# A change to a kernel

A Trainium2 kernel in Tile. Each change is traced through the code before it is run; then its result is given, and at the end why.

## The inputs

From the reference program:

~~~python
D_MODEL = 1024
BATCH = 1
SEQ = 2048
DEPTH = 1
PLE_DIM = 256
MLA_HEADS = 4
QK_NOPE_DIM = 128
QK_ROPE_DIM = 64
QK_HEAD_DIM = QK_NOPE_DIM + QK_ROPE_DIM
V_HEAD_DIM = 128
Q_LORA_RANK = 256
KV_LORA_RANK = 128
ROPE_THETA = 10000.0
MLA_WIDTH = MLA_HEADS * V_HEAD_DIM
Q_BLOCK = 128
MLSTM_HEADS = 4
MLSTM_HEAD_DIM = 128
MLSTM_WIDTH = MLSTM_HEADS * MLSTM_HEAD_DIM
CONV_WIDTH = 4
CHUNK = 64
D_MIX = MLA_WIDTH + MLSTM_WIDTH
IN_SIZES = (Q_LORA_RANK, KV_LORA_RANK, QK_ROPE_DIM, MLSTM_WIDTH, MLSTM_WIDTH, MLSTM_WIDTH, MLSTM_WIDTH, MLSTM_HEADS, MLSTM_HEADS)
D_IN = sum(IN_SIZES)
D_FF = ((8 * D_MODEL + 3 * 256 - 1) // (3 * 256)) * 256
EPS = 1e-6
kernel_name = "hymba_mla_mlstm_layer"
_drawn_inputs = setup_inputs
def setup_inputs(seed: int = 0) -> dict:
    key = jax.random.key(seed)
    ks = jax.random.split(key, 26)
    f32 = jnp.float32
    def nrm(k, shape, scale):
        return jax.random.normal(k, shape, f32) * scale
    def gain(k, shape):
        return 1.0 + 0.05 * jax.random.normal(k, shape, f32)
    L = DEPTH
    x = nrm(ks[0], (BATCH, SEQ, D_MODEL), 1.0)
    p = nrm(ks[1], (DEPTH, BATCH, SEQ, PLE_DIM), 1.0)
    offset = jax.random.randint(ks[2], (BATCH, 1), 0, 1024, dtype=jnp.int32)
    positions = (offset + jnp.arange(SEQ, dtype=jnp.int32)[None, :]).astype(jnp.int32)
    return {
        "x": x,
        "p": p,
        "positions": positions,
        "attn_pre_norm": gain(ks[3], (L, D_MODEL)),
        "attn_post_norm": gain(ks[4], (L, D_MODEL)),
        "w_in": nrm(ks[5], (L, D_MODEL, D_IN), D_MODEL ** -0.5),
        "q_norm": gain(ks[6], (L, Q_LORA_RANK)),
        "kv_norm": gain(ks[7], (L, KV_LORA_RANK)),
        "w_uq": nrm(ks[8], (L, Q_LORA_RANK, MLA_HEADS * QK_HEAD_DIM), Q_LORA_RANK ** -0.5),
        "w_ukv": nrm(ks[9], (L, KV_LORA_RANK, MLA_HEADS * (QK_NOPE_DIM + V_HEAD_DIM)), KV_LORA_RANK ** -0.5),
        "conv_w": nrm(ks[10], (L, CONV_WIDTH, 2 * MLSTM_WIDTH), CONV_WIDTH ** -0.5),
        "conv_b": nrm(ks[11], (L, 2 * MLSTM_WIDTH), 0.02),
        "gate_bias_i": nrm(ks[12], (L, MLSTM_HEADS), 0.1),
        "gate_bias_f": 3.0 + nrm(ks[13], (L, MLSTM_HEADS), 0.5),
        "mlstm_norm": gain(ks[14], (L, MLSTM_WIDTH)),
        "w_out": nrm(ks[15], (L, D_MIX, D_MODEL), D_MIX ** -0.5),
        "ffn_pre_norm": gain(ks[16], (L, D_MODEL)),
        "ffn_post_norm": gain(ks[17], (L, D_MODEL)),
        "w_gate": nrm(ks[18], (L, D_MODEL, D_FF), D_MODEL ** -0.5),
        "w_up": nrm(ks[19], (L, D_MODEL, D_FF), D_MODEL ** -0.5),
        "w_down": nrm(ks[20], (L, D_FF, D_MODEL), D_FF ** -0.5),
        "w_ple_proj": nrm(ks[21], (L, PLE_DIM, D_MODEL), PLE_DIM ** -0.5),
        "w_ple_gate": nrm(ks[22], (L, D_MODEL, D_MODEL), D_MODEL ** -0.5),
    }
def setup_inputs(seed=0):
    import zlib
    import numpy as np
    out = dict(_drawn_inputs(seed))
    spreads = {}
    factors = {'q_norm': 7.204,
     'kv_norm': 4.168,
     'conv_b': 28.607,
     'gate_bias_i': 200.0,
     'gate_bias_f': 30.832,
     'mlstm_norm': 8.0}
    for name, (base, spread) in spreads.items():
        noise = np.random.default_rng([zlib.crc32(name.encode()), seed]).standard_normal(out[name].shape)
        drawn = base * np.exp(spread * noise) if base else spread * noise
        out[name] = __import__('jax').numpy.asarray(drawn.astype(out[name].dtype))
    for name, factor in factors.items():
        out[name] = (out[name] * factor).astype(out[name].dtype)
    return out
~~~

## The kernel

This version passes the check below. Parts that the changes do not touch are left out, as marked.

~~~python
import math
from contextlib import ExitStack
import concourse.bass as bass
import concourse.tile as tile
from concourse import mybir
F32 = mybir.dt.float32
F32R = mybir.dt.float32r
I32 = mybir.dt.int32
AF = mybir.ActivationFunctionType
ALU = mybir.AluOpType
AX = mybir.AxisListType
PSUM = bass.MemoryType.PSUM
DRAM = bass.MemoryType.DRAM
P = 128
D = 1024
T = 2048
TB = 512
NB = T // TB
KD = D // P
# ... lines 20 to 22 left out
H = 4
# ... lines 24 to 29 left out
def two_pi_parts():
    import numpy as np
    from fractions import Fraction
    pi = Fraction("3.14159265358979323846264338327950288419716939937510582097494459")
    rest, parts = 2 * pi, []
    for _ in range(6):
        e = math.floor(math.log2(float(rest)))
        step = Fraction(2) ** (e - 10)
        part = (rest // step) * step
        parts.append(float(part))
        rest -= part
    return parts
# ... lines 42 to 48 stand in the diff
    def setup(self):
        nc, a = self.nc, self.a
        c = self.const = self.pool(self.ctx, "const")
        self.dram = self.pool(self.ctx, "dram", space=DRAM)
        def const(name, shape):
            t = c.tile(shape, F32, name=name)
            nc.scalar.dma_start(out=t, in_=a[name])
            return t
        self.vecs = const("vecs", [P, 48])
        self.ident = const("ident", [P, P])
        nc.vector.tensor_scalar(self.vecs[:, 8:10], self.vecs[:, 8:10], QK_SCALE, None, ALU.mult)
        self.convp = const("convp", [P, 40])
        self.ones = c.tile([P, P], F32, name="ones")
        nc.vector.memset(self.ones, 1.0)
        R = H * T // P
        self.cols = c.tile([P, 3, R], F32, name="g_cols")
        self.dec = c.tile([P, R], F32, name="g_dec")
        self.rmean = {}
        for n in (1024, 256, 128):
            self.rmean[n] = c.tile([P, 1], F32, name=f"rmean{n}")
# ... lines 69 to 75 stand in the diff
        self.so = [dt([H, P, 2 * TB], F32, name=f"so{i}") for i in range(2)]
        self.q_n = [dt([H, P, TB], F32, name=f"q_n{b}") for b in range(NB)]
        self.k_n = [dt([H, P, TB], F32, name=f"k_n{b}") for b in range(NB)]
        self.v_n = [dt([4, P, H * P], F32, name=f"v_n{b}") for b in range(NB)]
        self.q_r = [dt([2, P, TB], F32, name=f"q_r{b}") for b in range(NB)]
        self.k_r = [dt([64, TB], F32, name=f"k_r{b}") for b in range(NB)]
        self.mix = [dt([2 * H, P, TB], F32, name=f"mix{b}") for b in range(NB)]
        self.y1 = [dt([KD, P, TB], F32, name=f"y1_{b}") for b in range(NB)]
        self.h1 = [dt([KD, P, TB], F32, name=f"h1_{b}") for b in range(NB)]
# ... lines 85 to 91 stand in the diff
    def split(self, src, hi, lo, hi_eng="act", lo_eng="dve"):
        if hi_eng == "act":
            self.nc.scalar.copy(out=hi, in_=src)
        else:
            self.nc.vector.tensor_copy(out=hi, in_=src)
        self.tt(lo_eng, lo, src, hi.bitcast(F32), ALU.subtract)
    def mm3(self, out, w, x, start, stop):
        mm = self.nc.tensor.matmul
        mm(out, w[0], x[0], start=start, stop=False)
        mm(out, w[0], x[1], start=False, stop=False)
        mm(out, w[1], x[0], start=False, stop=stop)
    def rsqrt(self, pool, name, m, shape):
        v = self.nc.vector
        y = pool.tile(shape, F32, name=name + "_y", bufs=2)
        b = pool.tile(shape, F32, name=name + "_b", bufs=2)
        v.tensor_scalar(y.bitcast(I32), m.bitcast(I32), -0.5, MAGIC_RSQRT, ALU.mult, ALU.add)
        for _ in range(3):
            v.tensor_tensor(b, y, y, ALU.mult)
            v.scalar_tensor_tensor(b, b, -0.5, m, ALU.mult, ALU.mult)
            v.scalar_tensor_tensor(y, b, 1.5, y, ALU.add, ALU.mult)
        return y
    def rms_begin(self, pool, acc, n, name="nrm"):
        nc = self.nc
        st = self.aux()
        for j in range(4):
            nc.tensor.matmul(st[:, j:j + 1], acc[:, j * P:(j + 1) * P], self.rmean[n], start=True, stop=True)
# ... lines 118 to 142 stand in the diff
        return self.psx.tile([P, TB], F32, name="psx")
    def square_sum(self, acc, src, first, eng="pool"):
        nc, g = self.nc, self.g
        if first:
            nc.scalar.activation(out=acc, in_=src, func=AF.Square)
            return
        sq = g.tile([P, TB], F32, name="sq", bufs=self.sq_bufs)
        nc.scalar.activation(out=sq, in_=src, func=AF.Square)
        self.tt(eng, acc, acc, sq, ALU.add)
    def acc_tile(self):
        return self.g.tile([P, TB], F32, name="acc", bufs=self.acc_bufs)
    def load(self, src):
        t = self.g.tile([P, TB], F32, name="ld", bufs=self.ld_bufs)
        self.nc.sync.dma_start(out=t, in_=src)
        return t
    def x_pair(self, src, lo_eng="dve"):
        g = self.g
        hi = g.tile([P, TB], F32R, name="xh", bufs=28)
        lo = g.tile([P, TB], F32R, name="xl", bufs=28)
        self.split(src, hi, lo, "act", lo_eng)
        return hi, lo
    def w_pair(self, src, n=TB, lo_eng="dve"):
        g = self.g
        hi = g.tile([P, TB], F32R, name="wh", bufs=self.w_bufs)
        lo = g.tile([P, TB], F32R, name="wl", bufs=self.w_bufs)
        self.split(src[:, :n], hi[:, :n], lo[:, :n], "act", lo_eng)
        return hi, lo
    def w_load(self, src, n=TB):
        t = self.g.tile([P, TB], F32, name="wr", bufs=self.wr_bufs)
        self.nc.sync.dma_start(out=t[:, :n], in_=src)
        return t
    def x_ops(self, get):
        g, tt = self.g, self.tt
        ops = [[] for _ in range(7)]
# ... lines 177 to 184 stand in the diff
            ops[1].append(self.x_pair(t2, "pool"))
            ops[2].append(self.x_pair(b21, "pool"))
            tt("dve", b12, b22, b12, ALU.subtract)
            ops[3].append(self.x_pair(b12, "dve"))
            ops[4].append(self.x_pair(t1, "pool"))
            tt("dve", b21, t2, b21, ALU.subtract)
            ops[5].append(self.x_pair(b21, "dve"))
            ops[6].append(self.x_pair(b22, "pool"))
        return ops
    def w_ops(self, w1, w2):
        g, tt = self.g, self.tt
# ... lines 196 to 202 stand in the diff
        tt("dve", s2, s1, a11, ALU.subtract)
        o1 = self.w_pair(s2)
        o2 = self.w_pair(a12, lo_eng="pool")
        tt("pool", a21, a11, a21, ALU.subtract)
        o3 = self.w_pair(a21)
        o4 = self.w_pair(s1)
        o5 = self.w_pair(a22, lo_eng="pool")
        tt("dve", a12, a12, s2, ALU.subtract)
        o6 = self.w_pair(a12)
        return [o0, o1, o2, o3, o4, o5, o6]
    def strassen(self, xo, pairs, emit):
        nc, g, tt = self.nc, self.g, self.tt
        def ct():
            return g.tile([P, TB], F32, name="ct", bufs=self.ct_bufs)
        def prod(ps, w, x, kk, start, stop):
            s = slice(kk * P, (kk + 1) * P)
            self.mm3(ps, (w[0][:, s], w[1][:, s]), x[kk], start, stop)
        n = len(pairs)
        for j, (w1, w2) in enumerate(pairs):
            wo = self.w_ops(w1, w2)
            ps = [self.bank() for _ in range(7)]
            if j in (0, n - 1):
# ... lines 225 to 237 stand in the diff
            c1, u2, c2, u3, c5, c22 = (ct() for _ in range(6))
            nc.scalar.copy(out=c1, in_=p1)
            tt("dve", u2, p6, c1, ALU.add)
            nc.scalar.copy(out=c2, in_=p2)
            tt("pool", c1, c2, c1, ALU.add)
            emit(j, 0, 0, c1)
            tt("dve", u3, p7, u2, ALU.add)
            nc.scalar.copy(out=c5, in_=p5)
            tt("dve", c22, p5, u3, ALU.add)
            emit(j, 1, 1, c22)
            tt("dve", u3, u3, p4, ALU.subtract)
            emit(j, 1, 0, u3)
            tt("pool", u2, c5, u2, ALU.add)
            tt("dve", u2, p3, u2, ALU.add)
            emit(j, 0, 1, u2)
    def phase1(self):
        nc, a, V = self.nc, self.a, self.vecs
        st = ExitStack()
        with st:
            g = self.g = self.pool(st, "inp")
# ... lines 258 to 334 stand in the diff
                rot = []
                for i in range(2):
                    ps = self.bank()
                    for k in range(2):
# ... lines 339 to 345 stand in the diff
                    cs, sn = self.angles(b)
                    for z, (x, y, op) in enumerate(((0, 1, ALU.subtract), (1, 0, ALU.add))):
                        t1 = g.tile([P, TB], F32, name="ct", bufs=self.ct_bufs)
                        t2 = g.tile([P, TB], F32, name="ct", bufs=self.ct_bufs)
                        nc.vector.tensor_tensor(t1, rot[x], cs, ALU.mult)
                        nc.vector.tensor_tensor(t2, rot[y], sn, ALU.mult)
                        nc.gpsimd.tensor_tensor(t1, t1, t2, op)
                        nc.sync.dma_start(out=self.q_r[b][z], in_=t1)
                    self.rope_key(b, cs, sn)
    def angles(self, b):
        out = []
        for z in range(2):
            t = self.g.tile([P, TB], F32, name="ld", bufs=self.ld_bufs)
            for j in range(4):
                self.nc.sync.dma_start(out=t[32 * j:32 * j + 32, :], in_=self.cs[z, 32 * b:32 * b + 32, :])
            out.append(t)
        return out
    def rope_key(self, b, cs, sn):
        nc = self.nc
        tok = slice(b * TB, (b + 1) * TB)
        kc, ks = (self.g.tile([P, TB], F32, name="ld", bufs=self.ld_bufs) for _ in range(2))
        nc.sync.dma_start(out=kc[0:64], in_=self.kg[0:64, tok])
        nc.sync.dma_start(out=ks[0:32], in_=self.kg[32:64, tok])
        nc.sync.dma_start(out=ks[32:64], in_=self.kg[0:32, tok])
        nc.vector.tensor_tensor(kc[0:64], kc[0:64], cs[0:64], ALU.mult)
        nc.gpsimd.tensor_tensor(ks[0:64], ks[0:64], sn[0:64], ALU.mult)
# ... lines 372 to 410 stand in the diff
                    raws[i] = [g.tile([P, T2 + 3], F32, name="raw", bufs=2), 0]
                    raw = raws[i][0]
                    if tb == 0:
                        nc.gpsimd.memset(raw[:, 0:3], 0.0)
                    else:
                        nc.gpsimd.tensor_copy(out=raw[:, 0:3], in_=halo[:, i, :])
                raw = raws[i][0]
                nc.scalar.copy(out=raw[:, 3 + t * TB:3 + (t + 1) * TB], in_=c)
                raws[i][1] += 1
                if raws[i][1] == 2:
                    nc.gpsimd.tensor_copy(out=new_halo[:, i, :], in_=raw[:, T2:T2 + 3])
                    cw = self.convp[:, 5 * i:5 * i + 5]
                    for o in (0, TB):
                        cv = g.tile([P, TB], F32, name="cv", bufs=1)
                        nc.scalar.activation(out=cv, in_=raw[:, o:o + TB], func=AF.Identity,
                                             scale=cw[:, 0:1], bias=cw[:, 4:5])
                        for k in range(1, 4):
                            nc.vector.scalar_tensor_tensor(cv, raw[:, o + k:o + k + TB], cw[:, k:k + 1], cv,
                                                           ALU.mult, ALU.add)
                        nc.scalar.activation(out=cv, in_=cv, func=AF.Silu)
                        nc.sync.dma_start(out=self.qk[tb][i, :, o:o + TB], in_=cv)
            elif i < 16:
                nc.sync.dma_start(out=self.vT[tb][i - 12, :, t * TB:(t + 1) * TB], in_=c)
            else:
                h = i - 16
                nc.scalar.activation(out=c, in_=c, func=AF.Sigmoid)
                nc.gpsimd.tensor_tensor(c, c, V[:, 11 + h:12 + h].broadcast_to([P, TB]), ALU.mult)
# ... lines 438 to 487 stand in the diff
        with st:
            mp = self.mp = self.pool(st, "mlstm")
            self.psM = self.pool(st, "psM", bufs=2, space=PSUM)
            self.psO = self.pool(st, "psO", bufs=1, space=PSUM)
            self.psS = self.pool(st, "psS", bufs=3, space=PSUM)
            self.psT = self.pool(st, "psT", bufs=2, space=PSUM)
            self.Cst = mp.tile([P, H, 130], F32, name="Cst", bufs=2)
            nc.vector.memset(self.Cst, 0.0)
            self.mask2 = mp.tile([P, P], F32, name="mask2")
            nc.sync.dma_start(out=self.mask2, in_=a["mask_sl"])
            self.vaug = []
            for i in range(3):
                t = mp.tile([P, H, 130], F32, name=f"vaug{i}")
                nc.gpsimd.memset(t[:, :, 128:130], 1.0)
                self.vaug.append(t)
            self.attention(st)
    def gates(self):
# ... lines 505 to 507 left out
        R = H * NC
        def g(name, shape=(R, P)):
            return gp.tile(list(shape), F32, name="g_" + name, bufs=1)
        rows = []
        for _ in range(2):
            x = gp.tile([P, 4, P], F32, name="ct", bufs=self.ct_bufs)
# ... lines 514 to 516 left out
        self.rd = self.dram.tile([2, R, P], F32, name="g_rd")
        i16, f16 = rows[0:2]
        nc.sync.dma_start(out=i16, in_=self.kg[64:68].rearrange("h (c l) -> (h c) l", l=P))
        nc.sync.dma_start(out=f16, in_=self.kg[68:72].rearrange("h (c l) -> (h c) l", l=P))
        v.tensor_scalar(i16, i16, gb[:, 0:1], None, ALU.add)
        v.tensor_scalar(f16, f16, gb[:, 1:2], None, ALU.add)
        t, e = rows[2:4]
        v.scalar_tensor_tensor(t, f16, -1.0, f16, ALU.mult, ALU.max)
        act(out=e, in_=t, func=AF.Exp, scale=-1.0)
# ... lines 526 to 566 left out
    def mlstm(self, gi):
# ... lines 568 to 572 left out
        def bank():
            return self.psM.tile([P, TB], F32, name="ps_m")
# ... lines 575 to 582 left out
        for cc in range(2):
            c = 2 * gi + cc
            cs = slice(cc * P, (cc + 1) * P)
# ... lines 586 to 611 left out
            for hh in range(2):
                hs = (2 * hh, 2 * hh + 1)
                kv = bank().rearrange("p (a x) -> p a x", a=2)
# ... lines 615 to 642 left out
        for cc in range(2):
            cs = slice(cc * P, (cc + 1) * P)
# ... lines 645 to 649 left out
    def attention(self, st):
# ... lines 651 to 664 left out
        for h in range(H):
            self.kn, self.vn = [], []
            for qb in range(NB):
                self.kn.append(self.fetch(self.k_n[qb][h], "kn", 6))
                self.vn.append(self.fetch(self.v_n[qb][:, :, h * P:(h + 1) * P].rearrange("t p d -> p t d"), "vn", 6))
                if h == 0:
                    raw = ap.tile([P, TB], F32, name="araw", bufs=3)
                    for z in range(2):
                        nc.sync.dma_start(out=raw[64 * z:64 * z + 64], in_=self.k_r[qb])
                    hi, lo = (ap.tile([P, TB], F32R, name=f"kr{s}_{qb}") for s in range(2))
# ... lines 675 to 679 left out
    def fetch(self, src, name, bufs):
        ap = self.ap
        raw = ap.tile([P, TB], F32, name="araw", bufs=3)
# ... lines 683 to 686 left out
        hi = ap.tile([P, TB], F32R, name=name + "h", bufs=bufs)
        lo = ap.tile([P, TB], F32R, name=name + "l", bufs=bufs)
        self.split(raw, hi, lo, "act", "pool")
        return hi, lo
    def attend(self, h, qb):
# ... lines 692 to 695 left out
        raw = ap.tile([P, TB], F32, name="araw", bufs=3)
# ... lines 697 to 699 left out
        nc.scalar.copy(out=qr, in_=raw)
# ... lines 701 to 705 left out
        for j in range(4):
            qs = slice(j * P, (j + 1) * P)
            for c in range(nch):
                diag = c == qb
# ... lines 710 to 730 left out
        else:
            rs = ap.tile([P, 4], F32, name="rs", bufs=2)
# ... lines 733 to 739 left out
            v.tensor_tensor(fac, fac, rs.unsqueeze(2).broadcast_to([P, 4, nch]), ALU.mult)
        for c in range(nch):
            for j in range(4):
# ... lines 743 to 746 left out
                else:
                    nc.gpsimd.tensor_tensor(sl, sl, fac[:, j, c:c + 1].broadcast_to([P, w]), ALU.mult)
        o_ps = self.psO.tile([P, TB], F32, name="ps_o")
        nkt = 4 * qb + 4
        for kt in range(nkt):
            j0 = max(0, kt - 4 * qb)
            t_ps = self.psT.tile([P, TB], F32, name="ps_t")
            kc = slice((kt % 4) * P, (kt % 4 + 1) * P)
            for j in range(j0, 4):
                nc.tensor.transpose(t_ps[:, j * P:(j + 1) * P], pt[j, kt // 4][:, kc], self.ident)
            c0 = j0 * P
# ... lines 758 to 760 left out
            else:
                th = ap.tile([P, TB], F32R, name="pth", bufs=3)
                tl = ap.tile([P, TB], F32R, name="ptl", bufs=3)
                ph, pl = th[:, c0:], tl[:, c0:]
                a0, b0 = c0, 0
            nc.scalar.copy(out=ph[:, b0:], in_=t_ps[:, c0:])
            v.tensor_tensor(pl[:, b0:], t_ps[:, c0:], ph[:, b0:].bitcast(F32), ALU.subtract)
            vk = (vn[kt // 4][0][:, kc], vn[kt // 4][1][:, kc])
            self.mm3(o_ps[:, a0:], vk, (ph, pl), kt == 0, kt == nkt - 1)
        o = ap.tile([P, TB], F32, name="ao", bufs=2)
        nc.scalar.copy(out=o, in_=o_ps)
        nc.sync.dma_start(out=self.mix[qb][h], in_=o)
    def phase3(self):
        nc, a, V = self.nc, self.a, self.vecs
        st = ExitStack()
        with st:
            g = self.g = self.pool(st, "ffn")
# ... lines 778 to 784 stand in the diff
                for t in range(2):
                    accs[2 * tb + t] = self.acc_tile()
                seen = set()
                def emit(j, n, t, c):
                    b = 2 * tb + t
                    nc.sync.dma_start(out=dst[b][2 * j + n], in_=c)
                    self.square_sum(accs[b], c, b not in seen)
                    seen.add(b)
                self.strassen(xo, [(w[2 * j], w[2 * j + 1]) for j in range(nt // 2)], emit)
            acc1 = {}
            def first_norm(b, r):
                acc = self.acc_tile()
                for n in range(KD):
                    y = self.load(self.y1[b][n])
                    x = self.load(a["xT"][n, :, b * TB:(b + 1) * TB])
                    nc.vector.scalar_tensor_tensor(y, y, V[:, 16 + n:17 + n], r, ALU.mult, ALU.mult)
                    nc.vector.tensor_tensor(y, y, x, ALU.add)
                    nc.sync.dma_start(out=self.h1[b][n], in_=y)
                    self.square_sum(acc, y, n == 0)
                if b < 2:
                    self.later.append(lambda: rf.__setitem__(b, self.rms_begin(g, acc, 1024, f"rf{b}")))
                else:
                    self.rms_later(acc, 1024, lambda r: make_f(b, r))
            def make_f(b, r):
                for n in range(KD):
                    x = self.load(self.h1[b][n])
                    nc.vector.scalar_tensor_tensor(x, x, V[:, 24 + n:25 + n], r, ALU.mult, ALU.mult)
                    nc.sync.dma_start(out=self.f[b][n], in_=x)
                f_done.append(b)
            for tb in range(2):
                xo = self.x_ops(lambda k, t: self.load(self.mix[2 * tb + t][k]))
                linear(xo, a["w_out"], KD, tb, self.y1, acc1)
                for b in (2 * tb, 2 * tb + 1):
                    self.rms_later(acc1[b], 1024, lambda r, b=b: first_norm(b, r))
            for tb in range(2):
                def get(k, t):
                    b = 2 * tb + t
                    x = self.load(self.h1[b][k])
                    nc.vector.scalar_tensor_tensor(x, x, V[:, 24 + k:25 + k], r[t], ALU.mult, ALU.mult)
                    return x
# ... lines 825 to 833 left out
            for b in range(NB):
                xs = [self.x_pair(self.load(self.hf[b][k]), "pool" if k % 3 == 0 else "dve") for k in range(KF)]
                acc = self.acc_tile()
                for n in range(KD):
                    ps = self.bank()
# ... lines 839 to 847 left out
                    y = g.tile([P, TB], F32, name="ct", bufs=self.ct_bufs)
# ... lines 849 to 856 left out
    def second_norm(self, b, r):
        nc, V = self.nc, self.vecs
# ... lines 859 to 878 left out
    def embed(self, tb, xo):
        nc, a, g = self.nc, self.a, self.g
        pp = []
        for t in range(2):
            for k in range(2):
                x = self.load(a["pT"][k, :, (2 * tb + t) * TB:(2 * tb + t + 1) * TB])
                hi = g.tile([P, TB], F32R, name="acc", bufs=self.acc_bufs)
                lo = g.tile([P, TB], F32R, name="ppl", bufs=4)
# ... lines 887 to 889 left out
        def emit(j, n, t, c):
# ... lines 891 to 896 left out
            ps = self.aux()
# ... lines 898 to 904 left out
            else:
                hi, lo = xo[0][i] if i < 4 else xo[6 if t else 2][i - 4]
# ... lines 907 to 918 left out
def layout(inp):
# ... lines 920 to 931 left out
    kg = np.zeros((D, P), np.float32)
# ... lines 933 to 935 left out
    a["w_in"] = f(tiles(np.concatenate([w[:, 0:384], kg, mq, mk, mv, mo], axis=1)))
# ... lines 937 to 939 left out
    a["w_uq"] = f(tiles(np.concatenate(cols, axis=1)).transpose(1, 0, 2).reshape(P, 1536))
# ... lines 941 to 948 left out
    vecs = np.zeros((P, 48), np.float32)
# ... lines 950 to 958 left out
    a["ropec"] = f(np.tile(inv, 4)[:, None])
# ... lines 960 to 980 left out
~~~

## The check

Each version is built for the chip and then run in the instruction-level simulator with its race detector on. The run must end, and the outputs must be finite and agree with the reference within bounds. A version can fail by a data race, a semaphore race, a deadlock, NaN or inf, wrong values, a read of memory that it has not written, or a refusal by the build. The simulator fills memory that was never written with NaN and refuses most reads of bytes that still belong to an earlier tile. Tile gives a tile its slot at its first write; tiles of one tag take their slots in the order in which the code first writes them, while other ready work may be reordered; a deadlock over slots is found when the kernel is built.

## Change 1, to the kernel above

~~~diff
--- before.py
+++ after.py
@@ -42,7 +42,7 @@
 class Layer:
     def __init__(self, ctx, tc, a):
         self.ctx, self.tc, self.nc, self.a = ctx, tc, tc.nc, a
-        self.later = []
+        self.later, self.side = [], []
     def pool(self, stack, name, bufs=1, space=None):
         kw = {} if space is None else {"space": space}
         return stack.enter_context(self.tc.tile_pool(name=name, bufs=bufs, **kw))
@@ -69,7 +69,6 @@
             nc.vector.memset(self.rmean[n], 1.0 / n)
         dt = self.dram.tile
         self.lat_raw = [dt([3, P, TB], F32, name=f"lat_raw{b}") for b in range(NB)]
-        self.lat = [dt([3, P, TB], F32, name=f"lat{b}") for b in range(NB)]
         self.kg = dt([72, T], F32, name="kg")
         self.qk = [dt([8, P, 2 * TB], F32, name=f"qk{i}") for i in range(2)]
         self.vT = [dt([H, P, 2 * TB], F32, name=f"vT{i}") for i in range(2)]
@@ -85,7 +84,6 @@
         self.hf = [dt([KF, P, TB], F32, name=f"hf{b}") for b in range(NB)]
         self.y2 = [dt([KD, P, TB], F32, name=f"y2_{b}") for b in range(NB)]
         self.f = [dt([KD, P, TB], F32, name=f"f{b}") for b in range(NB)]
-        self.u = [dt([KD, P, TB], F32, name=f"u{b}") for b in range(2)]
         self.h2 = [dt([KD, P, TB], F32, name=f"h2_{b}") for b in range(NB)]
     def tt(self, eng, out, x, y, op):
         (self.nc.gpsimd if eng == "pool" else self.nc.vector).tensor_tensor(out=out, in0=x, in1=y, op=op)
@@ -118,25 +116,35 @@
         m = pool.tile([P, 4], F32, name=name + "_m", bufs=2)
         nc.vector.tensor_scalar(m, st[:, 0:4], EPS, None, ALU.add)
         return self.rsqrt(pool, name, m, [P, 4])
-    def rms_end(self, pool, y):
+    def rms_diag(self, pool, y):
+        dg = pool.tile([P, 4, P], F32, name="tt", bufs=self.tt_bufs)
+        self.nc.vector.tensor_tensor(dg, self.ident.unsqueeze(1).broadcast_to([P, 4, P]),
+                                     y.unsqueeze(2).broadcast_to([P, 4, P]), ALU.mult)
+        return dg
+    def rms_end(self, pool, y, dg=None):
         nc = self.nc
+        if dg is None:
+            dg = self.rms_diag(pool, y)
         rb = self.aux()
-        for j in range(4):
-            dg = pool.tile([P, P], F32, name="nrm_dg", bufs=1)
-            nc.vector.tensor_scalar(dg, self.ident, y[:, j:j + 1], None, ALU.mult)
-            nc.tensor.matmul(rb[:, j * P:(j + 1) * P], self.ones, dg, start=True, stop=True)
+        nc.tensor.matmul(rb, self.ones, dg.rearrange("p a b -> p (a b)"), start=True, stop=True)
         r = pool.tile([P, TB], F32, name="nrm_r", bufs=2)
         nc.scalar.copy(out=r, in_=rb)
         return r
     def rms_later(self, acc, n, then):
         def begin():
             y = self.rms_begin(self.g, acc, n)
-            self.later.append(lambda: then(self.rms_end(self.g, y)))
+            def diag():
+                dg = self.rms_diag(self.g, y)
+                self.later.append(lambda: then(self.rms_end(self.g, y, dg)))
+            self.later.append(diag)
         self.later.append(begin)
     def run_later(self):
         todo, self.later = self.later, []
         for f in todo:
             f()
+    def tick(self):
+        if self.side:
+            self.side.pop(0)()
     def bank(self):
         return self.ps.tile([P, TB], F32, name="ps")
     def aux(self):
@@ -177,8 +185,8 @@
         for kk in range(4):
             b11, b12 = get(kk, 0), get(kk, 1)
             b21, b22 = get(4 + kk, 0), get(4 + kk, 1)
-            t1 = g.tile([P, TB], F32, name="tt", bufs=2)
-            t2 = g.tile([P, TB], F32, name="tt", bufs=2)
+            t1 = g.tile([P, TB], F32, name="tt", bufs=self.tt_bufs)
+            t2 = g.tile([P, TB], F32, name="tt", bufs=self.tt_bufs)
             ops[0].append(self.x_pair(b11, "pool"))
             tt("dve", t1, b12, b11, ALU.subtract)
             tt("dve", t2, b22, t1, ALU.subtract)
@@ -196,7 +204,7 @@
         a11, a12 = self.w_load(w1[:, 0:512]), self.w_load(w1[:, 512:1024])
         a21, a22 = self.w_load(w2[:, 0:512]), self.w_load(w2[:, 512:1024])
         def tmp():
-            return g.tile([P, TB], F32, name="st", bufs=2)
+            return g.tile([P, TB], F32, name="tt", bufs=self.tt_bufs)
         s1, s2 = tmp(), tmp()
         tt("pool", s1, a21, a22, ALU.add)
         o0 = self.w_pair(a11, lo_eng="pool")
@@ -225,13 +233,16 @@
                 for kk in range(4):
                     for i in range(7):
                         prod(ps[i], wo[i], xo[i], kk, kk == 0, kk == 3)
-                    if kk == 1:
+                        if i in (2, 5):
+                            self.tick()
+                    if kk in (0, 2):
                         self.run_later()
             else:
                 for i in range(7):
                     for kk in range(4):
                         prod(ps[i], wo[i], xo[i], kk, kk == 0, kk == 3)
-                    if i == 3:
+                    self.tick()
+                    if i in (1, 3, 5):
                         self.run_later()
             self.run_later()
             p1, p6, p2, p7, p5, p4, p3 = ps
@@ -258,77 +269,161 @@
             self.ps = self.pool(st, "ps", bufs=7, space=PSUM)
             self.psx = self.pool(st, "psx", bufs=1, space=PSUM)
             self.ld_bufs, self.w_bufs, self.ct_bufs = 5, 7, 8
-            self.wr_bufs, self.acc_bufs, self.sq_bufs = 5, 2, 1
-            halo = None
-            rs, xo = {}, {}
-            def x_src(k, b):
-                return a["xT"][k, :, b * TB:(b + 1) * TB]
-            def stats(t, get):
-                acc = self.acc_tile()
-                for k in range(KD):
-                    self.square_sum(acc, get(k, t), k == 0, "pool" if k % 2 else "dve")
-                return acc
-            def next_u(t, r):
-                for k in range(KD):
-                    x = self.load(x_src(k, 2 + t))
-                    nc.vector.scalar_tensor_tensor(x, x, V[:, k:k + 1], r, ALU.mult, ALU.mult)
-                    nc.sync.dma_start(out=self.u[t][k], in_=x)
-            def next_stats(t):
-                acc = stats(t, lambda k, t: self.load(x_src(k, 2 + t)))
-                self.rms_later(acc, 1024, lambda r: next_u(t, r))
+            self.wr_bufs, self.acc_bufs, self.sq_bufs, self.tt_bufs = 5, 2, 1, 3
+            self.acc_l, self.y_l = {}, {}
+            x0, rs = self.lead()
             def ops(get):
                 def unit(k, t):
                     x = get(k, t)
                     nc.vector.scalar_tensor_tensor(x, x, V[:, k:k + 1], rs[t], ALU.mult, ALU.mult)
                     return x
                 return self.x_ops(unit)
-            self.rope_tables()
-            first = {}
-            def keep(k, t):
-                if (k, t) not in first:
-                    if k == 7:
-                        x = g.tile([P, TB], F32, name="ld", bufs=self.ld_bufs)
+            def next_x(k, t):
+                return self.load(a["xT"][k, :, (2 + t) * TB:(3 + t) * TB])
+            ys = {}
+            def next_stats():
+                for t in range(2):
+                    acc = self.acc_tile()
+                    for k in range(KD):
+                        self.square_sum(acc, next_x(k, t), k == 0, "pool" if k % 2 else "dve")
+                        yield
+                    self.later.append(lambda t=t, acc=acc: ys.__setitem__(t, self.rms_begin(g, acc, 1024, "ys")))
+            self.side = list(self.rope_steps())
+            halo = self.project(0, ops(lambda k, t: x0[k, t]), None, next_stats())
+            while 1 not in ys:
+                self.run_later()
+            lat = self.query_latents(0)
+            rs = [self.rms_end(g, ys[t]) for t in range(2)]
+            self.queries(0, lat)
+            xo = ops(next_x)
+            self.project(1, xo, halo, None)
+            self.queries(1, self.query_latents(1))
+    def lead(self):
+        nc, a, g, V = self.nc, self.a, self.g, self.vecs
+        w, n = {}, 4
+        def weight(i, o):
+            raw = self.w_load(a["w_in"][i][:, o * 512:(o + 1) * 512])
+            if (i, o) == (3, 1):
+                hi, lo = (g.tile([P, TB], F32R, name="ct", bufs=self.ct_bufs) for _ in range(2))
+                self.split(raw, hi, lo, "act", "pool")
+                return hi, lo
+            return self.w_pair(raw, lo_eng="pool" if i % 2 else "dve")
+        def tl(name, dt=F32):
+            return g.tile([P, TB], dt, name=name, bufs=self.ld_bufs if name == "ld" else 28)
+        pair = [(tl("xh", F32R), tl("xl", F32R)) for _ in range(KD)]
+        rs, x0 = {}, {}
+        for name, at in (("ld", (0, 4, 10, 14, 17)), ("xh", (1, 3, 11, 13, 2, 7)), ("xl", (5, 15, 12, 6, 16))):
+            for i in at:
+                x0[i % 10, i // 10] = tl(name)
+        for t in range(2):
+            ps = [self.bank() for _ in range(n)]
+            acc = g.tile([P, TB], F32, name="ct", bufs=self.ct_bufs)
+            for k in range(KD):
+                x = x0[k, t]
+                hi, lo = pair[k]
+                nc.sync.dma_start(out=x, in_=a["xT"][k, :, t * TB:(t + 1) * TB])
+                nc.scalar.activation(out=hi, in_=x, func=AF.Copy, scale=V[:, k:k + 1])
+                nc.vector.scalar_tensor_tensor(lo, x, V[:, k:k + 1], hi.bitcast(F32), ALU.mult, ALU.subtract)
+                for i in range(n):
+                    if t == 0 and k % 4 == 0:
+                        w[i, k // 4] = weight(i, k // 4)
+                    s = slice(k % 4 * P, (k % 4 + 1) * P)
+                    wi = w[i, k // 4]
+                    self.mm3(ps[i], (wi[0][:, s], wi[1][:, s]), (hi, lo), k == 0, k == KD - 1)
+                self.square_sum(acc, x, k == 0, "pool")
+                if k == 2:
+                    self.run_later()
+            rs[t] = self.rms_end(g, self.rms_begin(g, acc, 1024))
+            for i in (2, 3, 0, 1):
+                c = g.tile([P, TB], F32, name="ct", bufs=self.ct_bufs)
+                nc.vector.tensor_tensor(c, ps[i], rs[t], ALU.mult)
+                self.latent(0, i, t, c)
+        return x0, rs
+    def latent(self, tb, i, t, c):
+        nc = self.nc
+        b = 2 * tb + t
+        if i == 3:
+            nc.sync.dma_start(out=self.kg[:, b * TB:(b + 1) * TB], in_=c[:72])
+            return
+        nc.sync.dma_start(out=self.lat_raw[b][i], in_=c)
+        kind = "kv" if i == 2 else "q"
+        first = (b, kind) not in self.acc_l
+        if first:
+            self.acc_l[b, kind] = self.acc_tile()
+        acc = self.acc_l[b, kind]
+        self.square_sum(acc, c, first)
+        if i == 2 or not first:
+            def begin():
+                self.y_l[b, kind] = self.rms_begin(self.g, acc, 128 if i == 2 else 256, "y" + kind)
+            self.later.append(begin)
+    def put(self, ps, dst, shape=None):
+        c = self.g.tile([P, TB], F32, name="ct", bufs=self.ct_bufs)
+        self.nc.scalar.copy(out=c, in_=ps)
+        self.nc.sync.dma_start(out=dst, in_=c if shape is None else c.rearrange("p (j d) -> p j d", j=shape))
+    def keys_values(self, tb):
+        nc, a, g, V = self.nc, self.a, self.g, self.vecs
+        st = {}
+        def normalise(t):
+            b = 2 * tb + t
+            if t == 0:
+                for z in range(2):
+                    st[z] = g.tile([P, 2 * TB + 3], F32R, name="raw", bufs=2)
+            x = self.load(self.lat_raw[b][2])
+            r = self.rms_end(g, self.y_l[b, "kv"])
+            nc.vector.scalar_tensor_tensor(x, x, V[:, 10:11], r, ALU.mult, ALU.mult)
+            s = slice(t * TB, (t + 1) * TB)
+            self.split(x, st[0][:, s], st[1][:, s], "act", "pool")
+        def weight(c0):
+            raw = self.w_load(a["w_ukv"][:, c0:c0 + 256], 256)
+            hi, lo = (g.tile([P, 256], F32R, name="wu" + z, bufs=1) for z in "hl")
+            self.split(raw[:, :256], hi, lo, "act", "pool")
+            st["w", c0] = hi, lo
+        def k_step(hh, i, t):
+            w = st["w", hh * 256]
+            s, x = slice(i * P, (i + 1) * P), slice(t * TB, (t + 1) * TB)
+            ps = self.aux()
+            self.mm3(ps, (w[0][:, s], w[1][:, s]), (st[0][:, x], st[1][:, x]), True, True)
+            self.put(ps, self.k_n[2 * tb + t][2 * hh + i])
+        def v_step(hh, t, jj):
+            w = st["w", 512 + hh * 256]
+            ps = self.aux()
+            for j in range(2):
+                s = slice(t * TB + (2 * jj + j) * P, t * TB + (2 * jj + j + 1) * P)
+                self.mm3(ps[:, j * 256:(j + 1) * 256], (st[0][:, s], st[1][:, s]), w, True, True)
+            dst = self.v_n[2 * tb + t][2 * jj:2 * jj + 2, :, hh * 256:(hh + 1) * 256]
+            self.put(ps, dst.rearrange("j p d -> p j d"), 2)
+        steps = [lambda: normalise(0), lambda: normalise(1)]
+        order = [c for hh in range(2) for c in (hh * 256, 512 + hh * 256)]
+        for n, c0 in enumerate(order):
+            new = []
+            hh = (c0 % 512) // 256
+            for x in range(2):
+                for y in range(2):
+                    if c0 < 512:
+                        new.append(lambda hh=hh, x=x, y=y: k_step(hh, x, y))
                     else:
-                        x = g.tile([P, TB], F32, name="xh" if k % 4 < 2 else "xl", bufs=28)
-                    nc.sync.dma_start(out=x, in_=x_src(k, t))
-                    first[k, t] = x
-                return first[k, t]
-            for k in (0, 4, 1, 5, 2, 6, 3, 7):
-                for t in range(2):
-                    keep(k, t)
-            for t in range(2):
-                rs[t] = self.rms_end(g, self.rms_begin(g, stats(t, keep), 1024))
-            xo = ops(keep)
-            halo = self.project(0, xo, None, next_stats)
-            self.up_proj(0)
-            xo = self.x_ops(lambda k, t: self.load(self.u[t][k]))
-            self.project(1, xo, halo, None)
-            self.up_proj(1)
-    def up_proj(self, tb):
-        nc, a, g = self.nc, self.a, self.g
-        lat = [[self.x_pair(self.load(self.lat[2 * tb + t][i]), "pool") for i in range(3)] for t in range(2)]
-        def put(ps, dst):
-            c = g.tile([P, TB], F32, name="ct", bufs=self.ct_bufs)
-            nc.scalar.copy(out=c, in_=ps)
-            nc.sync.dma_start(out=dst, in_=c)
-        def weight(name, c0):
-            return self.w_pair(self.w_load(a[name][:, c0:c0 + 512]), lo_eng="pool")
-        wk, wv = weight("w_ukv", 0), weight("w_ukv", 512)
+                        new.append(lambda hh=hh, x=x, y=y: v_step(hh, x, y))
+            at = len(steps) - (1 if n == 0 else 3)
+            old = steps[at]
+            steps[at] = lambda old=old, c0=c0: (old(), weight(c0))
+            steps += new
+        return steps
+    def query_latents(self, tb):
+        nc, g, V = self.nc, self.g, self.vecs
+        lat = []
         for t in range(2):
             b = 2 * tb + t
-            ckv = lat[t][2]
-            for h in range(H):
-                ps = self.bank()
-                s = slice(h * P, (h + 1) * P)
-                self.mm3(ps, (wk[0][:, s], wk[1][:, s]), ckv, True, True)
-                put(ps, self.k_n[b][h])
-            for j in range(4):
-                ps = self.bank()
-                s = slice(j * P, (j + 1) * P)
-                self.mm3(ps, (ckv[0][:, s], ckv[1][:, s]), wv, True, True)
-                put(ps, self.v_n[b][j])
+            r = self.rms_end(g, self.y_l[b, "q"])
+            lat.append([])
+            for i in range(2):
+                x = self.load(self.lat_raw[b][i])
+                nc.vector.scalar_tensor_tensor(x, x, V[:, 8 + i:9 + i], r, ALU.mult, ALU.mult)
+                lat[t].append(self.x_pair(x, "pool"))
+        return lat
+    def queries(self, tb, lat):
+        nc, a, g = self.nc, self.a, self.g
         for i0 in (2, 0, 1):
-            w = weight("w_uq", i0 * 512)
+            w = self.w_pair(self.w_load(a["w_uq"][:, i0 * 512:(i0 + 1) * 512]), lo_eng="pool")
             for t in range(2):
                 b = 2 * tb + t
                 cq = lat[t]
@@ -339,7 +434,7 @@
                         s = slice((2 * i + k) * P, (2 * i + k + 1) * P)
                         self.mm3(ps, (w[0][:, s], w[1][:, s]), cq[k], k == 0, k == 1)
                     if i0 < 2:
-                        put(ps, self.q_n[b][2 * i0 + i])
+                        self.put(ps, self.q_n[b][2 * i0 + i])
                     else:
                         rot.append(ps)
                 if i0 == 2:
@@ -372,39 +467,26 @@
         nc.vector.tensor_tensor(kc[0:32], kc[0:32], ks[0:32], ALU.subtract)
         nc.vector.tensor_tensor(kc[32:64], kc[32:64], ks[32:64], ALU.add)
         nc.sync.dma_start(out=self.k_r[b], in_=kc[0:64])
-    def project(self, tb, xo, halo, between):
+    def project(self, tb, xo, halo, stats):
         nc, a, g, V = self.nc, self.a, self.g, self.vecs
         T2 = 2 * TB
         new_halo = g.tile([P, 8, 3], F32, name="halo", bufs=2)
-        raws, acc_q, acc_kv = {}, {}, {}
-        order = [(2, 3), (0, 1)] + [(4 + 2 * i, 5 + 2 * i) for i in range(8)]
-        def normalise(b, idx, r, g0):
-            for j, i in enumerate(idx):
-                x = self.load(self.lat_raw[b][i])
-                nc.vector.scalar_tensor_tensor(x, x, V[:, g0 + j:g0 + j + 1], r, ALU.mult, ALU.mult)
-                nc.sync.dma_start(out=self.lat[b][i], in_=x)
+        raws = {}
+        order = [(12, 13)] + [(4 + 2 * i, 5 + 2 * i) for i in range(4)] + [(14, 15), (16, 17), (18, 19)]
+        if tb == 1:
+            order = [(2, 3), (0, 1)] + order
         def emit(j, n, t, c):
             i = order[j][n]
+            at = i, t
             b = 2 * tb + t
-            if tb == 1 and (j, n, t) == (3, 0, 0):
+            if tb == 1 and at == (4, 0):
                 self.gates()
-            if between is not None and j in (5, 6) and (n, t) == (0, 0):
-                between(j - 5)
-            if i == 3:
-                nc.sync.dma_start(out=self.kg[:, b * TB:(b + 1) * TB], in_=c[:72])
-            elif i < 3:
-                nc.sync.dma_start(out=self.lat_raw[b][i], in_=c)
-                accs, last = (acc_kv, True) if i == 2 else (acc_q, t in acc_q)
-                if t not in accs:
-                    accs[t] = self.acc_tile()
-                    self.square_sum(accs[t], c, True)
-                else:
-                    self.square_sum(accs[t], c, False)
-                if last:
-                    if i == 2:
-                        self.rms_later(accs[t], 128, lambda r: normalise(b, (2,), r, 10))
-                    else:
-                        self.rms_later(accs[t], 256, lambda r: normalise(b, (0, 1), r, 8))
+            if stats is not None and (n, t) != (0, 1):
+                next(stats, None)
+            if at == (14, 0):
+                self.side += self.keys_values(tb)
+            if i < 4:
+                self.latent(tb, i, t, c)
             elif i < 12:
                 i -= 4
                 if i not in raws:
@@ -438,50 +520,62 @@
                 nc.sync.dma_start(out=self.so[tb][h, :, t * TB:(t + 1) * TB], in_=c)
         w = a["w_in"]
         self.strassen(xo, [(w[p], w[q]) for p, q in order], emit)
+        while self.side:
+            self.tick()
         return new_halo
-    def rope_tables(self):
+    def rope_steps(self):
         nc, a, g = self.nc, self.a, self.g
         v, stt, ts, tt = nc.vector, nc.vector.scalar_tensor_tensor, nc.vector.tensor_scalar, nc.vector.tensor_tensor
         c2 = two_pi_parts()
-        def tl(name, dt=F32):
-            return g.tile([P, TB], dt, name="xh", bufs=28)
-        pos = tl("pos", I32)
-        for b in range(NB):
-            nc.scalar.dma_start(out=pos[32 * b:32 * b + 32, :],
-                                in_=a["positions"][b * TB:(b + 1) * TB].partition_broadcast(32))
-        r = tl("r")
-        ropec = g.tile([P, 1], F32, name="ropec")
-        nc.scalar.dma_start(out=ropec, in_=a["ropec"])
-        v.tensor_copy(out=r, in_=pos)
-        ts(r, r, ropec[:, 0:1], None, ALU.mult)
-        k, kh, kl = tl("k"), tl("kh", F32R), tl("kl")
-        for parts in (c2, c2[:4]):
+        f = math.factorial
+        m = {}
+        self.cs = self.dram.tile([2, P, TB], F32, name="cs")
+        def load():
+            ropec = m["ropec"] = g.tile([P, 1], F32, name="ropec")
+            nc.scalar.dma_start(out=ropec, in_=a["ropec"])
+            t = [g.tile([P, 2 * TB + 3], F32, name="raw", bufs=2) for _ in range(2)]
+            r, k, kl, kh = (t[i // 2][:, i % 2 * TB:(i % 2 + 1) * TB] for i in range(4))
+            pos = k.bitcast(I32)
+            for b in range(NB):
+                nc.scalar.dma_start(out=pos[32 * b:32 * b + 32, :],
+                                    in_=a["positions"][b * TB:(b + 1) * TB].partition_broadcast(32))
+            v.tensor_copy(out=r, in_=pos)
+            ts(r, r, ropec[:, 0:1], None, ALU.mult)
+            m["t"] = r, k, kl, kh
+        def turns():
+            r, k, kl, kh = m["t"]
             ts(k, r, 1.0 / (2.0 * math.pi), MAGIC_ROUND, ALU.mult, ALU.add)
             ts(k, k, MAGIC_ROUND, None, ALU.subtract)
-            v.tensor_copy(out=kh, in_=k)
-            tt(kl, k, kh.bitcast(F32), ALU.subtract)
+            v.tensor_copy(out=kh.bitcast(F32R), in_=k)
+            tt(kl, k, kh, ALU.subtract)
+        def reduce(parts):
+            r, k, kl, kh = m["t"]
             for c in parts:
-                stt(r, kh.bitcast(F32), -c, r, ALU.mult, ALU.add)
+                stt(r, kh, -c, r, ALU.mult, ALU.add)
                 stt(r, kl, -c, r, ALU.mult, ALU.add)
-        h, z, s, co = tl("h"), tl("z"), tl("s"), tl("c")
-        ts(h, r, 0.5, None, ALU.mult)
-        tt(z, h, h, ALU.mult)
-        f = math.factorial
-        ts(s, z, 1.0 / f(13), None, ALU.mult)
-        for d, sg in ((11, -1), (9, 1), (7, -1), (5, 1), (3, -1)):
-            stt(s, s, sg / f(d), z, ALU.add, ALU.mult)
-        stt(s, s, 1.0, h, ALU.add, ALU.mult)
-        ts(co, z, 1.0 / f(12), None, ALU.mult)
-        for d, sg in ((10, -1), (8, 1), (6, -1), (4, 1), (2, -1)):
-            stt(co, co, sg / f(d), z, ALU.add, ALU.mult)
-        ts(co, co, 1.0, None, ALU.add)
-        sin, cos = k, kl
-        stt(sin, s, 2.0, co, ALU.mult, ALU.mult)
-        stt(cos, s, -2.0, s, ALU.mult, ALU.mult)
-        ts(cos, cos, 1.0, None, ALU.add)
-        self.cs = self.dram.tile([2, P, TB], F32, name="cs")
-        nc.scalar.dma_start(out=self.cs[0], in_=cos)
-        nc.scalar.dma_start(out=self.cs[1], in_=sin)
+        def square():
+            h, co, s, z = m["t"]
+            ts(h, h, 0.5, None, ALU.mult)
+            tt(z, h, h, ALU.mult)
+            ts(s, z, 1.0 / f(13), None, ALU.mult)
+            ts(co, z, 1.0 / f(12), None, ALU.mult)
+        def series(w, coefs):
+            h, co, s, z = m["t"]
+            x = co if w else s
+            for d, sg in coefs:
+                stt(x, x, sg / f(d), z, ALU.add, ALU.mult)
+        def last():
+            h, co, s, z = m["t"]
+            stt(s, s, 1.0, h, ALU.add, ALU.mult)
+            ts(co, co, 1.0, None, ALU.add)
+            stt(h, s, 2.0, co, ALU.mult, ALU.mult)
+            stt(z, s, -2.0, s, ALU.mult, ALU.mult)
+            ts(z, z, 1.0, None, ALU.add)
+            nc.scalar.dma_start(out=self.cs[0], in_=z)
+            nc.scalar.dma_start(out=self.cs[1], in_=h)
+        return [load, turns, lambda: reduce(c2[:3]), lambda: reduce(c2[3:]), turns, lambda: reduce(c2[:4]), square,
+                lambda: series(0, ((11, -1), (9, 1), (7, -1), (5, 1), (3, -1))),
+                lambda: series(1, ((10, -1), (8, 1), (6, -1), (4, 1), (2, -1))), last]
     def phase2(self):
         nc, a = self.nc, self.a
         st = ExitStack()
@@ -778,7 +872,7 @@
             self.ps = self.pool(st, "ps", bufs=7, space=PSUM)
             self.psx = self.pool(st, "psx", bufs=1, space=PSUM)
             self.ld_bufs, self.w_bufs, self.ct_bufs = 5, 7, 7
-            self.wr_bufs, self.acc_bufs, self.sq_bufs = 5, 4, 1
+            self.wr_bufs, self.acc_bufs, self.sq_bufs, self.tt_bufs = 5, 4, 1, 4
             rf, f_done = {}, []
             self.h2_done = 0
             def linear(xo, w, nt, tb, dst, accs, copy_eng="act"):
~~~

### Trace

1. The hunks, in the diff's order.
 - `__init__` adds `self.side`; `self.lat` and `self.u` (DRAM) go.
 - `rms_end` becomes one `[P,4,P]` diagonal in tag "tt" and one 512-column matmul. `rms_later` takes three rounds, and `tick` is new.
 - `x_ops` and `w_ops` temporaries share "tt" with `tt_bufs`; "st" goes.
 - `strassen` gains ticks and more `run_later` calls.
 - `phase1`, `lead`, `latent`, `put`, `keys_values`, `query_latents` and `queries` replace the opening, the `u` round trip and `up_proj`. Among their tags: ld, xh, xl, ct, wh, wl, acc, raw, wuh, wul.
 - `project` has new orders (8 pairs for tb 0, 10 for tb 1).
 - `rope_steps` works in two "raw" tiles. Phase 3 sets `tt_bufs` to 4.

2. `rms_end`. dg[p,a,b] = ident[p,b]·y[p,a]; with `self.ones` the matmul sums over p and gives y[b,a] at column a·128+b, which is what the four old matmuls gave. The output is 512 fp32, one bank, as the Trainium skill on PSUM requires. The SBUF inputs both start at partition 0.

3. `lead`, which tiles x0 holds. `i % 10, i // 10` over the three lists gives t=0: 0,4 (ld), 1,3,2,7 (xh), 5,6 (xl); t=1: 0,4,7 (ld), 1,3 (xh), 5,2,6 (xl). All 16 keys occur once, and each is filled by the DMA in the loop before any read.

4. Does `x_ops` run out of xh? Live before it: 8 pair tiles, then dead once the lead matmuls end, plus 6 x0 tiles. kk=0 and kk=1 add 14 and release x0[1,0], x0[1,1]. kk=2 adds 7 and releases x0[2,0]. Entering kk=3: 21 + x0[3,0], x0[3,1], x0[7,0] = 24 of 28. Then `ops[0]` 25, and b11 dies after t1; `ops[1]`, `ops[2]`, `ops[3]` reach 27, and b12 dies; `ops[4]` and `ops[5]` reach 28. `ops[6]` needs b21's slot, which `ops[5]` has just finished reading. b22 is ld. It fits exactly, with slots from a free pool. For xl, kk=2 holds 14+3+7 = 24 and kk=3 has no x0 there.

5. Lead arithmetic. hi = Copy(x·V) on ScalarE with a `[P,1]` scale, a form the Trainium skill gives for ACTIVATE; lo = x·V − hi. The products are over unnormalised x, and `ps[i]` is multiplied by rs[t], a per-token factor broadcast over partitions, which commutes with the contraction. Only one tensor input is PSUM. `unit` scales x0 in place later.

6. Lead slots. Weights: 8 pairs, wh/wl hold 7, and (3,1) goes to ct. ct: acc, hi, lo and four c make 7 of 8. PSUM: 4 of 7 banks at t=0; at t=1 three are free and the fourth waits for a c read, whose rms matmuls stand earlier in PE order. acc (2): `acc_l[0,kv]` and `acc_l[0,q]` fill it, and t=1 needs them back; `run_later` at k==2 of t=1 runs both `begin`s first.

7. `y_l` lifetimes. "ykv_y" has 2 buffers for b=0,1, read in project(0), where `while self.side: self.tick()` drains the steps. b=2,3 come in project(1). "yq" is read in `query_latents` after each project. "ys" holds two.

8. `next_stats` needs 17 `next` calls to append its second closure. Emits with `(n, t) != (0, 1)` are 3 per pair, 24 over 8 pairs. The 17th falls in j=5, so `while 1 not in ys` ends. `rs` is rebound before `ops(next_x)`, and the closure reads the new list; nrm_r has 2 slots, and both latents' r are consumed before rs[1] is needed.

9. "raw" has 2 slots and three users. Rope takes both within the first two ticks. j=0 has 8 ticks (i in 2,5 over four kk), j=1 has 7, so step 10 runs at j=1, i=1, before the emits of (4,5) ask for raw. The convolution pairs end at j=4 (tb 0) or j=6 (tb 1). `keys_values` is queued at (14,0), so its raw tiles come after. No overlap remains.

10. Rope algebra: the tuple r,k,kl,kh is renamed h,co,s,z in `square`. r is halved in place, z = h², k and kl are dead by then. `reduce(c2[:3])`, `reduce(c2[3:])`, `turns`, `reduce(c2[:4])` is the old sequence. z ends as cos to cs[0], h as sin to cs[1], before `angles` reads them. `pos` aliases k and is consumed by the copy into r before `turns` writes k.

11. `wuh`/`wul` with `bufs=1`. For n=1, `at = len(steps) - 3` = 6−3 = 3: `weight(512)` follows step 3, while steps 4 and 5 still read weight(0). Does that lock? The second wuh write waits for the matmuls of steps 4 and 5. Step 5 needs the single psx bank, hence step 4's ScalarE copy, which the code places after the weight's ScalarE split. In strict code order on ScalarE that would be a cycle. The slot is taken at the first write, however, and other ready work may be moved ahead: step 4's put is of tags psx and ct, neither dependent on wuh. Steps 4 and 5 need st[0], st[1], the weight(0) tiles, psx and ct, and nothing of weight(512). No dependency cycle is left; the split is simply scheduled later.

12. Does the delayed split starve wr? It holds one of 5; the next `w_ops` needs 4. On tb 0 steps 3, 4, 5 are ticks i=3,4,5 of j=6, so the hold ends before the next `w_ops`. n=2 gives at=7 and n=3 gives at=11, the same shape.

13. `k_step`: columns hh·256+i·128 are head 2hh+i. `v_step`: token tile 2jj+j to rows of `v_n`, columns hh·256; two completed groups in one bank, one after the other. All 8 + 8 outputs are written, over columns 0 to 1023 of st, the only ones written.

14. "tt" with 3: s1, s2 and one dg, or t1, t2 and one dg. In phase 3 two dg can stand beside s1, s2 of one pair: 4 of 4. Hidden waits in phase 3 (825–833, 839–878) are not shown, so their round counts are not judged.

15. Orders. project(0) covers 4..19, lead 0..3. tb 1 covers all. `gates` at (4,0) is j=3, after kg at j=0.

16. SBUF in phase 1. With 32-byte padding: "st" −4096, "nrm_dg" −512, tt +2048, wu +2048, three new statistic names +576: +64 bytes. The visible sum is 97·2048 + 8256 + 2048 + 192 + 32 + 768 + 2496 = 212448 against about 212992, with `gates` tiles partly left out, so the total cannot be closed; the growth is tiny. Phase 3 shrinks by 512.

17. Weighing. The riskiest new access is the second wuh write with one slot; it closes because the put of step 4 is ready work of other tags. Next are the exact xh fit, closed by `ops[5]` releasing b21, and the unseen byte margin. No fault follows from the printed lines, so the forecast is that the version passes.

Verdict before the run: it passes the check (chance of passing: 81 in 100).

### Result

The version passed the check.

## Why change 1 passed

A near version deadlocked:

~~~text
DeadlockException: Deadlock detected!
Tile ld_2649 (needed by I-2650, InstDMACopy from kernel.py::451) is waiting for a slot of tag 'ld' (without tag= or offset=, a tile's tag is its name) of pool 'inp' (bufs=5); all of that tag's slots are held by ld_2590, ld_2597, ld_2610, ld_2617, ld_2644.
Tile wr_3158 (needed by I-3159, InstDMACopy from kernel.py::180) is waiting for a slot of tag 'wr' (without tag= or offset=, a tile's tag is its name) of pool 'inp' (bufs=5); all of that tag's slots are held by wr_2999, wr_3001, wr_3003, wr_3005, wr_3156.
[cut]
~~~

From that version to this one:

~~~diff
--- before.py
+++ after.py
@@ -293,9 +293,10 @@
             while 1 not in ys:
                 self.run_later()
+            lat = self.query_latents(0)
             rs = [self.rms_end(g, ys[t]) for t in range(2)]
-            self.queries(0)
+            self.queries(0, lat)
             xo = ops(next_x)
             self.project(1, xo, halo, None)
-            self.queries(1)
+            self.queries(1, self.query_latents(1))
     def lead(self):
         nc, a, g, V = self.nc, self.a, self.g, self.vecs
@@ -408,6 +409,6 @@
             steps += new
         return steps
-    def queries(self, tb):
-        nc, a, g, V = self.nc, self.a, self.g, self.vecs
+    def query_latents(self, tb):
+        nc, g, V = self.nc, self.g, self.vecs
         lat = []
         for t in range(2):
@@ -419,4 +420,7 @@
                 nc.vector.scalar_tensor_tensor(x, x, V[:, 8 + i:9 + i], r, ALU.mult, ALU.mult)
                 lat[t].append(self.x_pair(x, "pool"))
+        return lat
+    def queries(self, tb, lat):
+        nc, a, g = self.nc, self.a, self.g
         for i0 in (2, 0, 1):
             w = self.w_pair(self.w_load(a["w_uq"][:, i0 * 512:(i0 + 1) * 512]), lo_eng="pool")
~~~

The risky tag is `nrm_r`, with `bufs=2`. Four normalisers meet between the projections: the two of `self.query_latents(0)` and the two in `rs`. The `rs` pair stays live through `xo = ops(next_x)`, whose `unit` reads it. The line `lat = self.query_latents(0)` stands before `rs = [...]`, so both latent normalisers are read and done, and `rs` can take their slots.

In the near version `rs` was built first and held both slots. The normalisers inside `queries(0)` then waited for reads in `ops(next_x)`. Tiles of one tag are first written in code order, so the `ld` tiles of `queries` came ahead of those of `ops`.

The message fits: the five held `ld` tiles are likely the four latent loads and the first table of `angles`. Between `ld_2644` and `ld_2649` lie four ids, matching the four DMAs per table. The second table has no slot, so the loads of `ops` never start and `rs` is never released. The first `angles` table in turn waits for `rot`, which needs the latents. The `wr_3158` line is likely a consequence; the message is cut and does not print `nrm_r`.

The deciding rule is the check's stated slot order, with the counts from the code.

On a chip. No chip run of this version is shown, and a pass in the simulator leaves that open.

The trace in hindsight. Step 8 decided it: `nrm_r` has 2 slots and the latents' normalisers are consumed before `rs` needs them. It spent one clause there; the `ld` cycle that the other order would cause was not traced, and step 17 ranked the `wuh` write and the `xh` fit above it. The pass settles the `wuh` doubt of steps 11 and 12, the exact 28-tile `xh` fit of step 4, and the byte total of step 16, which could not be closed because `gates` is partly left out. Step 14's case of two diagonals in phase 3 rests partly on left-out lines; the pass shows no deadlock there.

To carry over. When a change moves a computation that takes slots of a two-buffer tag, count the tiles of that tag still live at that point, and check that their last readers do not need a slot of another tag queued behind the new waiter.
